# A change to a kernel

A Trainium2 kernel in Tile. Each change is traced through the code before it is run; then its result is given, and at the end why.

## The inputs

From the reference program:

~~~python
D_MODEL = 1024
BATCH = 1
SEQ = 256
DEPTH = 1
D_INNER = D_MODEL
M_WIDTH = D_INNER // 2
M_HEADS = 4
M_HEAD_DIM = M_WIDTH // M_HEADS
H_WIDTH = D_INNER - M_WIDTH
H_GROUPS = 8
HYENA_ORDER = 2
N_DIR = 2
CHUNK = 128
FILTER_EMB = 33
FILTER_HIDDEN = 64
N_SIN = 3
DECAY_TARGET = 1e-2
FAST_DECAY_PCT = 0.3
SLOW_DECAY_PCT = 1.5
D_FF = 4 * D_MODEL
N_GATE = 2 * N_DIR * M_HEADS
EPS = 1e-6
OFF_MQ = 0
OFF_MK = OFF_MQ + M_WIDTH
OFF_HV = OFF_MK + M_WIDTH
OFF_HX1 = OFF_HV + H_WIDTH
OFF_HX2 = OFF_HX1 + H_WIDTH
N_CONV = OFF_HX2 + H_WIDTH
OFF_MV = N_CONV
OFF_MO = OFF_MV + M_WIDTH
OFF_GATE = OFF_MO + M_WIDTH
N_IN = OFF_GATE + N_GATE
MIX_WIDTH = D_MODEL
ATTN_WIDTH = MIX_WIDTH // 2
POOL_WIDTH = MIX_WIDTH - ATTN_WIDTH
N_HEADS = 8
HEAD_DIM = ATTN_WIDTH // N_HEADS
DILATED_BRANCHES = ((128, 1), (512, 4), (2048, 16))
MAX_SPAN = 2048
Q_BLOCK = 128
POOL_WINDOWS = (2, 4, 8, 16)
POOL_GROUP = POOL_WIDTH // len(POOL_WINDOWS)
PEER_HEADS = 8
PEER_NKEYS = 128
N_MOD = 6
def setup_inputs(seed=0):
    out = dict(first_inputs(seed))
    for name, value in second_inputs(seed + 1).items():
        if name != "x":
            out[name + "_2"] = value
    return out
def setup_inputs(seed=0):
    import zlib
    import numpy as np
    out = dict(_drawn_inputs(seed))
    spreads = {}
    factors = {'b_ada_2': 7.25, 'norm1_g_2': 7.321, 'pool_scale_2': 5.168, 'norm2_g_2': 4.818}
    for name, (base, spread) in spreads.items():
        noise = np.random.default_rng([zlib.crc32(name.encode()), seed]).standard_normal(out[name].shape)
        drawn = base * np.exp(spread * noise) if base else spread * noise
        out[name] = __import__('jax').numpy.asarray(drawn.astype(out[name].dtype))
    for name, factor in factors.items():
        out[name] = (out[name] * factor).astype(out[name].dtype)
    return out
~~~

## The kernel

This version passes the check below. Parts that the changes do not touch are left out, as marked.

~~~python
import math
from contextlib import ExitStack
import numpy as np
import concourse.bass as bass
import concourse.tile as tile
from concourse import mybir
F32 = mybir.dt.float32
F32R = mybir.dt.float32r
I32 = mybir.dt.int32
U32 = mybir.dt.uint32
BF = mybir.dt.bfloat16
F16 = mybir.dt.float16
AF = mybir.ActivationFunctionType
OP = mybir.AluOpType
AX = mybir.AxisListType
S = 256
D = 1024
EPS = 1e-6
MAGIC = 12582912.0
RSQRT = (0.6758666038513184, 520012000.0, 1.6168338060379028, 2.0819191932678223, 1.9504718780517578)
NEG = -1e30
GATE = 32768.0
NBLK = 128
LEAD = 33
LAST = 3
SCRATCH = 44
_COLS = {}
def _cols_layout():
    if not _COLS:
        at = 0
        for name, n in (("mix_pre", 8), ("mlp_pre", 8), ("cw0", 20), ("cw1", 20), ("cw2", 20), ("cb", 20),
                        ("ynorm", 8), ("pool_scale", 4), ("c", 8), ("gate_b", 1), ("freq", 3), ("fb", 3)):
            _COLS[name] = (at, at + n)
            at += n
        _COLS["all"] = (0, at)
    return _COLS
CHUNKS = (("conv", 10), ("mv", 2), ("mo", 2), ("wout", 4), ("w1", 16), ("w2", 16),
          ("qkvu", 8), ("wout2", 4), ("wq", 8))
def kernel_body(tc, A, out):
    nc = tc.nc
    V, SC, G, PE = nc.vector, nc.scalar, nc.gpsimd, nc.tensor
    PS = bass.MemoryType.PSUM
# ... lines 43 to 47 left out
    with ExitStack() as top:
        res = top.enter_context(tc.tile_pool(name="res", bufs=1))
        actp = top.enter_context(tc.tile_pool(name="actp", bufs=1))
        tiny = top.enter_context(tc.tile_pool(name="tiny", bufs=2))
        xstack = ExitStack()
        xp = xstack.enter_context(tc.tile_pool(name="xp", bufs=1))
        pacc = top.enter_context(tc.tile_pool(name="pacc", bufs=1, space=PS))
        rings = [3, 0, 0, 0]
        def cycle(i, names):
            rings[i] += 1
            return pacc.tile([128, 512], F32, name=names[rings[i] % len(names)])
        def bank():
            return cycle(1, [f"bank{i}" for i in range(rings[0])])
        def hbank():
            return cycle(2, ("acc0", "acc1"))
        def mbank():
            return cycle(3, ("acc2", "acc3", "bank3"))
        turn = [0]
        def aux():
            turn[0] += 1
            return pacc.tile([128, 512], F32, name=f"acc{turn[0] % 4}")
        x = [xp.tile([128, D], F32, name=f"x{t}") for t in range(2)]
        for t in range(2):
            nc.sync.dma_start(x[t], A["x"][t])
        cols = res.tile([128, colmap["all"][1]], F32, name="cols")
        nc.sync.dma_start(cols, A["cols"])
        cst = res.tile([128, 128], F32, name="cst")
        nc.sync.dma_start(cst, A["ident"])
        def col(name, i):
            a, _ = colmap[name]
            return cols[:, a + i:a + i + 1]
        ident = cst
        ones = res.tile([128, 128], F32, name="ones")
        V.memset(ones, 1.0)
        def rsqrt(dst, ss, n, scale):
            v = tiny.tile([128, 8], F32, name="rs_v")[:, :n]
            t = tiny.tile([128, 8], F32, name="rs_t")[:, :n]
            k, m, c1, c2, c3 = RSQRT
            V.tensor_scalar(v, ss, -k * scale if isinstance(scale, float) else scale, -k * EPS, op0=OP.mult, op1=OP.add)
            V.tensor_scalar(dst.bitcast(I32), v.bitcast(I32), -0.5, m, op0=OP.mult, op1=OP.add)
            def square():
                if n == 1:
                    V.scalar_tensor_tensor(t, dst, v, dst, op0=OP.mult, op1=OP.mult)
                else:
                    V.tensor_mul(t, dst, dst)
                    V.tensor_mul(t, t, v)
            square()
            V.scalar_tensor_tensor(dst, t, c1, dst, op0=OP.add, op1=OP.mult)
            square()
            V.scalar_tensor_tensor(t, t, c2, t, op0=OP.add, op1=OP.mult)
            V.scalar_tensor_tensor(dst, t, c3, dst, op0=OP.add, op1=OP.mult)
        def sum_squares(src, scr):
            ss = tiny.tile([128, 3], F32, name="ss")
            if isinstance(src, (list, tuple)):
                for i in range(2):
                    SC.activation(scr[:, 512 * i:512 * i + 512], src[i], AF.Square, accum_out=ss[:, i:i + 1])
                V.tensor_add(ss[:, 2:3], ss[:, 0:1], ss[:, 1:2])
            else:
                SC.activation(scr, src, AF.Square, accum_out=ss[:, 2:3])
            return ss[:, 2:3]
        def row_rstd(src, scr):
            r = tiny.tile([128, 1], F32, name="rstd")
            rsqrt(r, sum_squares(src, scr), 1, 1.0 / D)
            return r
        def act_tile():
            act_tile.t = actp.tile([128, 8, 2, 256], F32R, name="act")
            return act_tile.t[:, :, 0, :], act_tile.t[:, :, 1, :]
        def transposed(src, hi, lo, scale, ks=range(8)):
            for k in ks:
                if k % 2 == 0:
                    p = bank()
                q = p[:, (k % 2) * 256:(k % 2) * 256 + 256]
                for t in range(2):
                    PE.transpose(q[:, t * 128:t * 128 + 128], src[t][:, k * 128:k * 128 + 128], ident)
                s = scale(k)
                SC.activation(hi[:, k, :], q, AF.Copy, scale=s)
                V.scalar_tensor_tensor(lo[:, k, :], q, s, hi[:, k, :].bitcast(F32), op0=OP.mult, op1=OP.subtract)
        def transposed_tile(src, t, hi, lo, scale, ks=range(8), reverse=False):
            ts = slice(t * 128, t * 128 + 128)
            for k0 in ks[::4]:
                p = bank()
                qs = {k: p[:, k % 4 * 128:k % 4 * 128 + 128] for k in range(k0, k0 + 4)}
                for k, q in qs.items():
                    PE.transpose(q, src[:, k * 128:k * 128 + 128], ident)
                for k, q in qs.items():
                    if reverse:
                        q = q[:, ::-1]
                    SC.activation(hi[:, k, ts], q, AF.Copy, scale=scale(k))
                    V.scalar_tensor_tensor(lo[:, k, ts], q, scale(k), hi[:, k, ts].bitcast(F32), op0=OP.mult,
                                           op1=OP.subtract)
        def bcast(name, t):
            a = A[name]
            nc.sync.dma_start(t, bass.AP(tensor=a.tensor, offset=a.offset, ap=[[0, 128], [1, a.shape[-1]]]))
            return t
        streams = ExitStack()
        raw = streams.enter_context(tc.tile_pool(name="raw", bufs=3, side="right"))
        whl = streams.enter_context(tc.tile_pool(name="whl", bufs=3, side="right"))
        more = ExitStack()
        whl2 = more.enter_context(tc.tile_pool(name="whl2", bufs=2, side="right"))
        ring = [0, [whl] * 3 + [whl2] * 2]
        rawring = [0, [raw] * 3]
        def load(name, i):
            pool = rawring[1][rawring[0] % len(rawring[1])]
            rawring[0] += 1
            r = pool.tile([128, 2048], F32, name="raw")
            nc.sync.dma_start(r, A["ws"][base[name] + i])
            return r
        def split(r, half, eng=V):
            pool = ring[1][ring[0] % len(ring[1])]
            ring[0] += 1
            h = pool.tile([128, 1024], F32R, name="whi")
            l = pool.tile([128, 1024], F32R, name="wlo")
            src = r[:, half * 1024:half * 1024 + 1024]
            SC.copy(h, src)
            eng.tensor_sub(l, src, h.bitcast(F32))
            return h, l
        def chunk(r, eng=(V, V)):
            hs = [split(r, 0, eng[0]), split(r, 1, eng[1])]
            def at(c, n):
                h, l = hs[c // 1024]
                c %= 1024
                return h[:, c:c + n], l[:, c:c + n]
            return at
        def mm3(o, lh, ll, rh, rl, start, stop):
            PE.matmul(o, ll, rh, start=start, stop=False)
            PE.matmul(o, lh, rl, start=False, stop=False)
            PE.matmul(o, lh, rh, start=False, stop=stop)
        def chan_pair(w, act):
            p, (hi, lo) = bank(), act
            for u in range(2):
                for k in range(8):
                    mm3(p[:, u * 256:u * 256 + 256], *w(k * 256 + u * 128, 128), hi[:, k, :], lo[:, k, :],
                        k == 0, k == 7)
            return p[:, :256], p[:, 256:]
        silc = xp.tile([128, 8], F32, name="silc")
        units = [0, 0]
        mods = {}
        g2keep = tc.dram_tile([128, D], F32, name="g2keep")
        def rada():
            units[1] += 1
            return ada.pools[units[1] % len(ada.pools)].tile([128, D], F32, name="rada")
        def ada(n):
            for v, k, r in ada.loaded:
                if k == 0:
                    mods[v] = (pm if v else xp).tile([128, D], F32, name=f"mod{v}")
                    G.memset(mods[v], 0.0)
                    nc.sync.dma_start(mods[v][0:1, :], A["b_ada"][:, v * D:v * D + D])
                tc.keep_in_program_order(SC.activation(r, r, AF.Copy, scale=silc[:, k:k + 1]))
                G.tensor_add(mods[v], mods[v], r)
            ada.loaded = []
            for _ in range(min(n, 48 - units[0])):
                r = rada()
                nc.sync.dma_start(r, A["ada"][units[0]])
                ada.loaded.append((*divmod(units[0], 8), r))
                units[0] += 1
        ada.loaded = []
        def ada_sum(v):
            m = mods[v]
            for n in range(2):
                p = bank()
                PE.matmul(p, ones, m[:, n * 512:n * 512 + 512], start=True, stop=True)
                SC.copy(m[:, n * 512:n * 512 + 512], p)
            if v in (1, 4):
                V.scalar_tensor_tensor(m, m, 1.0, bcast("norm1" if v == 1 else "norm2", rada()), op0=OP.add,
                                       op1=OP.mult)
        with ExitStack() as b1:
            p1 = b1.enter_context(tc.tile_pool(name="p1", bufs=1))
            s1 = b1.enter_context(tc.tile_pool(name="s1", bufs=2))
            yp = b1.enter_context(tc.tile_pool(name="yp", bufs=1))
            pas = ExitStack()
            pa = pas.enter_context(tc.tile_pool(name="pa", bufs=1))
            filt = ExitStack()
            p0 = filt.enter_context(tc.tile_pool(name="p0", bufs=1, side="right"))
            wgate = raw.tile([128, 2048], F32, name="raw")
            nc.sync.dma_start(wgate[:, :1024], A["wg"])
            hn = act_tile()
            scr = [p0.tile([128, D], F32, name=n) for n in ("ev", "od")]
            for t in range(2):
                r = row_rstd(x[t], scr[t])
                V.tensor_scalar(x[t], x[t], r, None, op0=OP.mult)
            transposed(x, hn[0], hn[1], lambda k: col("mix_pre", k))
            g = p1.tile([128, 256], F32, name="g")
            h, l = split(wgate, 0, G)
            p = bank()[:, :256]
            for k in range(8):
                s = slice(k * 128, k * 128 + 128)
                mm3(p, h[:, s], l[:, s], hn[0][:, k, :], hn[1][:, k, :], k == 0, k == 7)
            SC.activation(g, p, AF.Identity, bias=col("gate_b", 0))
            gf, ab, bc, cm, av = (p1.tile([64, 256], F32, name=n) for n in ("gf", "ab", "bc", "cm", "av"))
            V.tensor_copy(gf, g[64:])
            V.scalar_tensor_tensor(ab, gf, -1.0, gf, op0=OP.mult, op1=OP.max)
            SC.activation(ab, ab, AF.Exp, scale=-1.0)
            SC.activation(ab, ab, AF.Ln, bias=1.0)
            tc.keep_in_program_order(SC.activation(silc, cols[:, colmap["c"][0]:colmap["c"][1]], AF.Silu))
            V.scalar_tensor_tensor(gf, gf, 0.0, ab, op0=OP.min, op1=OP.subtract)
            G.memset(bc, 0.0)
            G.memset(cm, 0.0)
            V.tensor_tensor_scan(bc[0:4], gf[0:4], gf[0:4], 0.0, op0=OP.add, op1=OP.bypass)
            V.tensor_tensor_scan(bc[32:36, ::-1], gf[32:36, ::-1], gf[32:36, ::-1], 0.0, op0=OP.add, op1=OP.bypass)
            V.tensor_sub(av, g[:64], bc)
            V.tensor_tensor_scan(cm[0:4], av[0:4], av[0:4], 0.0, op0=OP.max, op1=OP.bypass)
            V.tensor_tensor_scan(cm[32:36, ::-1], av[32:36, ::-1], av[32:36, ::-1], 0.0, op0=OP.max, op1=OP.bypass)
            nm = p1.tile([64, 256], F32, name="ab")
            V.scalar_tensor_tensor(nm, bc, -1.0, cm, op0=OP.mult, op1=OP.subtract)
            V.tensor_scalar(cm, cm, -1.0, None, op0=OP.mult)
            aT = p1.tile([128, 2, 36], F32, name="aT")
            enm = p1.tile([128, 2, 36], F32, name="enm")
            def gate_tokens():
                p = bank()
                for st in range(2):
                    for i, v in enumerate((av, nm)):
                        c = 128 * i + 64 * st
                        PE.transpose(p[:, c:c + 64], v[:, st * 128:st * 128 + 128], ident[:64, :64])
                pv = p[:, :256].rearrange("p (a s r) -> p a s r", a=2, s=2)
                V.tensor_copy(aT, pv[:, 0, :, :36])
                V.tensor_copy(enm, pv[:, 1, :, :36])
            cv = {}
            tok = {}
            order = [("conv", j) for j in (4, 5, 0, 1, 2, 3)] + [("mv", 0), ("mv", 1)]
            order += [("conv", j) for j in range(6, 10)] + [("mo", 0), ("mo", 1)]
            ready = []
            def take(*which):
                for _ in range(2 - len(ready)):
                    if order:
                        ready.append((order[0], chunk(load(*order.pop(0)), (V, G))))
                at, w = ready.pop(0)
                assert at == which
                return w
            def conv_chunk(j):
                later = []
                w = take("conv", j)
                for u, p in enumerate(chan_pair(w, hn)):
                    i = 2 * j + u
                    first = pa.tile([128, 256], F32, name=f"cv{i}") if i < 8 else s1.tile([128, 256], F32, name="cvh")
                    SC.activation(first, p, AF.Identity, scale=col("cw1", i), bias=col("cb", i))
                    V.scalar_tensor_tensor(first[:, 1:], p[:, :255], col("cw0", i), first[:, 1:], op0=OP.mult,
                                           op1=OP.add)
                    if i < 8:
                        cv[i] = first
                        V.scalar_tensor_tensor(first[:, :255], p[:, 1:], col("cw2", i), first[:, :255], op0=OP.mult,
                                               op1=OP.add)
                        SC.activation(first, first, AF.Silu)
                        continue
                    r = s1.tile([128, 256], F32, name="cvr", bufs=4)
                    V.scalar_tensor_tensor(r[:, :128], p[:, 1:129], col("cw2", i), first[:, :128], op0=OP.mult,
                                           op1=OP.add)
                    V.scalar_tensor_tensor(r[:, 255:128:-1], p[:, 129:], col("cw2", i), first[:, 128:255],
                                           op0=OP.mult, op1=OP.add)
                    V.tensor_copy(r[:, 128:129], first[:, 255:])
                    grp, c = divmod(i - 8, 4)
                    if c == 0:
                        tok[grp] = p1.tile([128, 2, 512], F32, name=f"tok{grp % 2}")
                    later.append((grp, c, r))
                def tokens():
                    q = bank()
                    for u, (grp, c, r) in enumerate(later):
                        for t in range(2):
                            PE.transpose(q[:, (2 * u + t) * 128:(2 * u + t) * 128 + 128], r[:, t * 128:t * 128 + 128],
                                         ident)
                    grp, c, _ = later[0]
                    SC.copy(tok[grp][:, :, c * 128:c * 128 + 256].rearrange("p t (u c) -> p u t c", u=2),
                            q.rearrange("p (u t c) -> p u t c", u=2, t=2))
# ... lines 310 to 323 left out
            hyf = p0.tile([64, 256 + 64 * 3 + 2048], F32, name="hyf")
            nc.sync.dma_start(hyf, A["hyf"])
            tok4 = conv_chunk(4)
            masks = p0.tile([128, 256], F32, name="kk")
            nc.sync.dma_start(masks, A["masks"])
            identb = p1.tile([128, 128], BF, name="identb")
            G.tensor_copy(identb, ident)
            maskb = p1.tile([128, 256], BF, name="maskb")
# ... lines 332 to 334 left out
            def sine(i):
                p = hbank()[:64, :256]
                PE.matmul(p, hyf[:, 256 + 64 * i:320 + 64 * i], prev[0], start=True, stop=True)
                arg = p0.tile([64, 256], F32, name="arg")
                V.tensor_scalar(arg, p, col("fb", i)[:64], col("freq", i)[:64], op0=OP.add, op1=OP.mult)
                kk = p0.tile([128, 256], F32, name="kk")[:64]
                V.tensor_scalar(kk, arg, 1.0 / (2 * math.pi), MAGIC, op0=OP.mult, op1=OP.add)
                V.tensor_scalar(kk, kk, -MAGIC, None, op0=OP.add)
                V.scalar_tensor_tensor(arg, kk, -6.28125, arg, op0=OP.mult, op1=OP.add)
                V.scalar_tensor_tensor(arg, kk, -(2 * math.pi - 6.28125), arg, op0=OP.mult, op1=OP.add)
                V.tensor_scalar(arg, arg, 3.1415925, -3.1415925, op0=OP.min, op1=OP.max)
                nh = p0.tile([64, 256], F32, name="nh")
# ... lines 347 to 349 left out
            fdft = p0.tile([128, 512], F32, name="fdft")
            nc.sync.dma_start(fdft, A["fdft"])
            window = p0.tile([128, 1024], F32, name="window")
            nc.sync.dma_start(window, A["window"])
            dft = p1.tile([128, 1024], F32, name="dft")
            nc.sync.dma_start(dft, A["dft"])
            def filters(o):
                ev, od = (p0.tile([128, 2, 512], F32, name=n) for n in ("ev", "od"))
                for t in range(2):
# ... lines 359 to 362 left out
                    kf, kb = (p0.tile([128, 512], F32, name=n) for n in ("kf", "kb"))
# ... lines 364 to 370 left out
                for i, src in enumerate((ev, od)):
# ... lines 372 to 375 left out
                    e = p0.tile([128, 512], F32, name="ek")
                    SC.copy(e, pe)
                    s0, s1_ = spec[o, 0, i], spec[o, 1, i] = [p1.tile([128, 512], F32, name=f"sp{o}{k}{i}")
# ... lines 379 to 399 left out
            pb_ = hy.enter_context(tc.tile_pool(name="pb", bufs=2, side="right"))
            ada.pools = [hy.enter_context(tc.tile_pool(name="ra", bufs=2, side="right"))]
            ada(1)
            def fold(z):
                sd = pb_.tile([128, 2, 512], F32, name="sd")
                V.tensor_add(sd[:, 0], z[:, 0], z[:, 1])
                V.tensor_sub(sd[:, 1], z[:, 0], z[:, 1])
                return sd
            def hyena(o, z):
                sd = fold(z)
                ab_ = pb_.tile([128, 2, 2, 512], F32, name="ab", bufs=1)
                for k in range(2):
# ... lines 412 to 415 left out
                    for i, (ka, kb) in enumerate(((kc, ks), (ks, kc))):
                        t0, t1 = (pb_.tile([128, 512], F32, name=n) for n in ("t0", "t1"))
# ... lines 418 to 428 left out
                yA = pb_.tile([128, 512], F32, name="yA", bufs=1)
                SC.copy(yA, pA)
                zz = pb_.tile([128, 2, 512], F32, name="sd")
# ... lines 432 to 434 left out
            mv = [pa.tile([128, 4, 129], F32, name=f"mv{t}") for t in range(2)]
            mo = [pa.tile([128, 512], F32, name=f"mo{t}") for t in range(2)]
# ... lines 437 to 442 left out
            def mlstm_weights(h):
# ... lines 444 to 448 left out
                for d in range(2):
# ... lines 450 to 453 left out
                    w = pa.tile([128, 384], F32, name="w", bufs=4)
                    for st, (a, b, t0) in enumerate(cols_of):
                        dg = 256 * st
                        PE.matmul(e[:, a:b], sel, cm[:, t0:t0 + b - a], start=True, stop=False)
                        PE.matmul(e[:, dg:dg + 128], identb, maskb[:, 128 * d:128 * d + 128], start=False, stop=True)
                        tc.keep_in_program_order(SC.activation(w[:, a:b], e[:, a:b], AF.Exp, bias=aT[:, st, r:r + 1]))
                        V.scalar_tensor_tensor(w[:, a:b], w[:, a:b], 128 ** -0.5,
                                               sp[:, st * 256 + t0:st * 256 + t0 + b - a], op0=OP.mult, op1=OP.mult)
                    ws.append(w)
                return ws
            def mlstm_heads(h, ws):
                hs = slice(h * 128, h * 128 + 128)
                for d in range(2):
# ... lines 467 to 475 left out
                    den = s1.tile([128, 2], F32, name="den")
# ... lines 477 to 479 left out
                    for t in range(2):
                        if d == 0:
                            SC.activation(yy[t][:, hs], nv[:, t, :128], AF.Copy, scale=den[:, t:t + 1])
                        else:
                            V.scalar_tensor_tensor(yy[t][:, hs], nv[:, t, :128], den[:, t:t + 1], yy[t][:, hs],
                                                   op0=OP.mult, op1=OP.add)
            tc.keep_in_program_order(SC.activation(enm, enm, AF.Exp))
            z = hyena(0, tok[0])
            w0 = mlstm_weights(0)
# ... lines 489 to 511 left out
            for t in range(2):
                V.tensor_mul(z[:, t], z[:, t], tok[2][:, t])
                sq = pb_.tile([128, 512], F32, name="t0")
                SC.activation(sq, z[:, t], AF.Square)
                ss = s1.tile([128, 8], F32, name="hss")
                V.tensor_reduce(ss, sq.rearrange("p (g c) -> p g c", g=8), axis=AX.X, op=OP.add)
                rs = s1.tile([128, 8], F32, name="hrs")
                rsqrt(rs, ss, 8, 1.0 / 64)
                V.tensor_mul(yy[t][:, 512:].rearrange("p (h c) -> p h c", h=8),
                             z[:, t].rearrange("p (h c) -> p h c", h=8), rs[:, :, None].to_broadcast([128, 8, 64]))
            next(gate)
            ada(0)
            yt_ = yp.tile([128, 8, 2, 256], F32R, name="yt")
            yt = (yt_[:, :, 0, :], yt_[:, :, 1, :])
            for t in range(2):
                transposed_tile(yy[t], t, *yt, lambda k: col("ynorm", k), range(4, 8), t == 1)
            for t in range(2):
                hm = yy[t][:, :512]
                V.tensor_mul(hm, hm, mo[t])
                sq = pb_.tile([128, 512], F32, name="t0")
                ss = s1.tile([128, 4], F32, name="gss")
                for h in range(4):
                    hs = slice(h * 128, h * 128 + 128)
                    SC.activation(sq[:, hs], hm[:, hs], AF.Square, accum_out=ss[:, h:h + 1])
                rs = s1.tile([128, 4], F32, name="grs")
                rsqrt(rs, ss, 4, 1.0 / 128)
                V.tensor_mul(hm.rearrange("p (h c) -> p h c", h=4), hm.rearrange("p (h c) -> p h c", h=4),
                             rs[:, :, None].to_broadcast([128, 4, 128]))
                transposed_tile(yy[t], t, *yt, lambda k: col("ynorm", k), range(4))
            hy.close()
            pas.close()
            pe = b1.enter_context(tc.tile_pool(name="pe", bufs=1))
            for t in range(2):
                nc.sync.dma_start(x[t], A["x"][t])
            mid = ExitStack()
            pm = mid.enter_context(tc.tile_pool(name="pm", bufs=1, side="right"))
            xs = [pm.tile([128, D], F32, name=f"xs{t}") for t in range(2)]
            halves = [slice(n * 512, n * 512 + 512) for n in range(2)]
            def out_proj(name, act, order, late, eng=(V, V)):
                acc = [[pacc.tile([128, 512], F32, name=f"acc{2 * t + n}") for n in range(2)] for t in range(2)]
                ws = {}
                def part(c, t):
                    if c not in ws:
                        ws[c] = chunk(load(name, c), eng)
                    s = slice(t * 128, t * 128 + 128)
                    for kk in range(2):
                        for n in range(2):
                            mm3(acc[t][n], act[0][:, 2 * c + kk, s], act[1][:, 2 * c + kk, s],
                                *ws[c](kk * 1024 + n * 512, 512), c == order[0] and kk == 0,
                                c == order[-1] and kk == 1)
                for c in order[:-late]:
                    for t in range(2):
                        part(c, t)
                        yield acc
                for t in range(2):
                    for c in order[-late:]:
                        part(c, t)
                        yield acc
            def sum_halves(src, keep=lambda ins: ins):
                ss = tiny.tile([128, 3], F32, name="ss")
                for n in range(2):
                    junk = pm.tile([128, 512], F32, name="junk", bufs=2)
                    keep(SC.activation(junk, src[n], AF.Square, accum_out=ss[:, n:n + 1]))
                V.tensor_add(ss[:, 2:3], ss[:, 0:1], ss[:, 1:2])
                return ss[:, 2:3]
            def residual(t, acc, gain, lacks=None):
                ss = sum_halves(acc)
                for n, s in enumerate(halves):
                    if lacks is None:
                        V.tensor_mul(xs[t][:, s], acc[n], gain[:, s])
                    else:
                        V.scalar_tensor_tensor(xs[t][:, s], acc[n], lacks[0], gain[:, s], op0=OP.mult, op1=OP.mult)
                r = tiny.tile([128, 1], F32, name="rstd")
                rsqrt(r, ss, 1, 1.0 / D if lacks is None else lacks[1])
                for s in halves:
                    V.scalar_tensor_tensor(x[t][:, s], xs[t][:, s], r, x[t][:, s], op0=OP.mult, op1=OP.add)
            def tok_pairs(ws, act, space):
                turned = {}
                for t in range(2):
                    ts = slice(t * 128, t * 128 + 128)
                    for j, w in enumerate(ws):
                        p = bank()[:, :256]
                        for k in range(8):
                            mm3(p, act[0][:, k, ts], act[1][:, k, ts], *w(k * 256, 256), k == 0, k == 7)
                        turned[j, t] = space(256)
                        SC.copy(turned[j, t], p)
                pairs = []
                for j in range(len(ws)):
                    q = bank()
                    for t in range(2):
                        for u in range(2):
                            PE.transpose(q[:, u * 256 + t * 128:u * 256 + t * 128 + 128],
                                         turned[j, t][:, u * 128:u * 128 + 128], ident)
                    pairs.append((q[:, :256], q[:, 256:]))
                return pairs
            gain = bcast("norm_mix_post", pe.tile([128, D], F32, name="gain"))
            for acc in out_proj("wout", yt, (2, 3, 0, 1), 2):
                pass
            rings[0] = 4
            hm = act_tile()
            for t in range(2):
                residual(t, acc[t], gain)
                if t == 0:
                    ada_sum(0)
                transposed_tile(x[t], t, hm[0], hm[1], lambda k: col("mlp_pre", k))
        with ExitStack() as b2:
            p2 = b2.enter_context(tc.tile_pool(name="p2", bufs=1))
            raw2 = b2.enter_context(tc.tile_pool(name="raw2", bufs=2))
            rawring[1] = [raw] * 3 + [raw2] * 2
            s2 = b2.enter_context(tc.tile_pool(name="s2", bufs=2))
            ada.pools = [b2.enter_context(tc.tile_pool(name="ra", bufs=6))]
            gain = bcast("norm_mlp_post", p2.tile([128, D], F32, name="gain"))
            lacks = []
            def first_rms():
                for t in range(2):
                    r, k = (p2.tile([128, 1], F32, name=f"{n}{t}") for n in ("la", "lk"))
                    rsqrt(r, sum_halves([x[t][:, s] for s in halves], tc.keep_in_program_order), 1, 1.0 / D)
                    V.tensor_mul(r, r, r)
                    V.scalar_tensor_tensor(k, r, -RSQRT[0] / D, r, op0=OP.mult, op1=OP.mult)
                    lacks.append((r, k))
            def relu2(pair):
                hs = []
                for u, p in enumerate(pair):
                    rl = s2.tile([128, 256], F32, name="relu")
                    SC.activation(rl, p, AF.Relu)
                    V.scalar_tensor_tensor(rl, p, 0.0, rl, op0=OP.max, op1=OP.mult)
                    hh = s2.tile([128, 256], F32R, name=f"hh{u}")
                    hl = s2.tile([128, 256], F32R, name=f"hl{u}")
                    SC.copy(hh, rl)
                    V.tensor_sub(hl, rl, hh.bitcast(F32))
                    hs.append((hh, hl))
                return hs
            hs = [relu2(p) for p in tok_pairs([chunk(load("w1", c), (G, G)) for c in range(2)], hm,
                                               lambda n: s2.tile([128, n], F32, name="turned", bufs=4))]
            acc = [[pacc.tile([128, 512], F32, name=f"acc{2 * t + n}") for n in range(2)] for t in range(2)]
            def w2_part(c, w, kk, t):
                s = slice(t * 128, t * 128 + 128)
                for n in range(2):
                    mm3(acc[t][n], hs[c][kk][0][:, s], hs[c][kk][1][:, s], *w(kk * 1024 + n * 512, 512),
                        c == 0 and kk == 0, c == 15 and kk == 1)
            ws2 = {}
            for c in range(16):
                if c == 14:
                    hs.append(relu2(chan_pair(chunk(load("w1", 15)), hm)))
                ws2[c] = chunk(load("w2", c), (V, V) if c else (G, G))
                if 0 < c < 14:
                    hs.append(relu2(chan_pair(chunk(load("w1", c + 1)), hm)))
                if c < 14:
                    for kk in range(2):
                        for t in range(2):
                            w2_part(c, ws2[c], kk, t)
                else:
                    for kk in range(2):
                        w2_part(c, ws2[c], kk, 0)
                if c == 1:
                    first_rms()
                ada(3 if c < 15 else 0)
                if c in (7, 10):
                    ada_sum(c // 3 - 1)
            for c in (14, 15):
                for kk in range(2):
                    w2_part(c, ws2[c], kk, 1)
            def modulated(i, t, h):
                r = tiny.tile([128, 1], F32, name="rstd")
                rsqrt(r, sum_halves([x[t][:, s] for s in halves]), 1, 1.0 / D)
                ts = slice(t * 128, t * 128 + 128)
                for n, s in enumerate(halves):
                    V.scalar_tensor_tensor(xs[t][:, s], x[t][:, s], r, mods[3 * i + 1][:, s], op0=OP.mult, op1=OP.mult)
                    V.tensor_add(xs[t][:, s], xs[t][:, s], mods[3 * i][:, s])
                    p = bank()
                    for k in range(4):
                        PE.transpose(p[:, k * 128:k * 128 + 128], xs[t][:, n * 512 + k * 128:n * 512 + k * 128 + 128],
                                     ident)
                    p = p.rearrange("p (k t) -> p k t", k=4)
                    SC.copy(h[0][:, 4 * n:4 * n + 4, ts], p)
                    V.tensor_sub(h[1][:, 4 * n:4 * n + 4, ts], p, h[0][:, 4 * n:4 * n + 4, ts].bitcast(F32))
            hn = act_tile()
            for t in range(2):
                residual(t, acc[t], gain, lacks[t])
                if t == 0:
                    ada_sum(3)
                    ada_sum(4)
                modulated(0, t, hn)
        rawring[1] = [raw] * 3
        xkeep = [tc.dram_tile([128, D], F32, name=f"xkeep{t}") for t in range(2)]
        with ExitStack() as b3:
            p3 = b3.enter_context(tc.tile_pool(name="p3", bufs=1))
            s3 = b3.enter_context(tc.tile_pool(name="s3", bufs=2))
            dbias = p3.tile([128, 8, 384], F32, name="dbias")
            va = [p3.tile([128, 512], F32, name=f"va{t}") for t in range(2)]
            qk = [p3.tile([128, 256], F32, name=f"qk{i}") for i in range(8)]
            mt = [p3.tile([128, 8, 256], F32R, name="mt_" + n) for n in ("hi", "lo")]
            ps = [bank(), bank()]
            wv = [chunk(load("qkvu", 4 + c), (G, G)) for c in range(2)]
            for t in range(2):
                s = slice(t * 128, t * 128 + 128)
                for k in range(8):
                    mm3(ps[t], hn[0][:, k, s], hn[1][:, k, s], *wv[k // 4](k % 4 * 512, 512), k == 0, k == 7)
                SC.copy(va[t], ps[t])
            nc.sync.dma_start(dbias, A["dbias"])
            icnt = bcast("icnt", p3.tile([128, 1024], F32, name="icnt"))
            poolw = p3.tile([128, 4, 128], F32, name="poolw")
            nc.sync.dma_start(poolw, A["pool_w"])
            rings[0] = 2
            def among(names):
                turn[0] += 1
                return pacc.tile([128, 512], F32, name=names[turn[0] % len(names)])
            def halves_of(j, eng, evac):
                st = {}
                def step(u):
                    if u == 0:
                        st["w"], st["p"] = chunk(load("qkvu", j), eng), bank()
                    p = st["p"][:, u * 256:u * 256 + 256]
                    for k in range(8):
                        mm3(p, *st["w"](k * 256 + u * 128, 128), hn[0][:, k, :], hn[1][:, k, :], k == 0, k == 7)
                    evac(u, p)
                return [lambda: step(0), lambda: step(1)]
            def queries(j, eng):
                return halves_of(j, eng, lambda u, p: SC.copy(qk[2 * j + u], p))
            unit = {}
            def scores(t, hp, names):
                n = 128 * (t + 1)
                sp = [among(names) for _ in range(2)]
                sc = s3.tile([128, 2, 256], F32, name="sc", bufs=4)
                mx = s3.tile([128, 8], F32, name="mx", bufs=4)
                for u in range(2):
                    us = slice(64 * u, 64 * u + 64)
                    PE.matmul(sp[u][:, :n], qk[hp][us, t * 128:t * 128 + 128], qk[4 + hp][us, :n], start=True,
                              stop=True)
                for u in range(2):
                    V.tensor_tensor_reduce(sc[:, u, :n], sp[u][:, :n], dbias[:, 2 * hp + u, 128 * t:128 * t + n],
                                           op0=OP.add, op1=OP.max, scale=1.0, scalar=-3e38, accum_out=mx[:, u:u + 1])
                V.tensor_scalar(mx[:, 2:4], mx[:, 0:2], -0.125, None, op0=OP.mult)
                for u in range(2):
                    SC.activation(sc[:, u, :n], sc[:, u, :n], AF.Exp, scale=0.125, bias=mx[:, 2 + u:3 + u],
                                  accum_out=mx[:, 4 + u:5 + u])
                V.reciprocal(mx[:, 6:8], mx[:, 4:6])
                for u in range(2):
                    V.tensor_scalar(sc[:, u, :n], sc[:, u, :n], mx[:, 6 + u:7 + u], None, op0=OP.mult)
                unit[t, hp] = sc
            def transposes(t, hp, names):
                sc, tp = unit[t, hp], among(names)
                n = t + 1
                for u in range(2):
                    for st in range(n):
                        c = (u * n + st) * 128
                        PE.transpose(tp[:, c:c + 128], sc[:, u, st * 128:st * 128 + 128], ident)
                pT = s3.tile([128, 512], F32, name="pT")
                SC.copy(pT[:, :256 * n], tp[:, :256 * n])
                unit[t, hp] = pT
            def values(t, hp, po):
                pT, n = unit[t, hp], t + 1
                for u in range(2):
                    h = 2 * hp + u
                    o = po[64 * u:64 * u + 64, t * 256 + hp % 2 * 128:t * 256 + hp % 2 * 128 + 128]
                    for st in range(n):
                        c = (u * n + st) * 128
                        PE.matmul(o, va[st][:, h * 64:h * 64 + 64], pT[:, c:c + 128], start=st == 0, stop=st == t)
            def mixed(t, a, po):
                v = po[:, t * 256:t * 256 + 256].rearrange("p (h t) -> p h t", h=2)
                o = [m[:, 2 * a:2 * a + 2, t * 128:t * 128 + 128] for m in mt]
                SC.copy(o[0], v)
                V.tensor_sub(o[1], v, o[0].bitcast(F32))
            md = {}
            def pooling(g, p):
                uu = s3.tile([128, 272], F32, name="uu")
                G.memset(uu[:, :16], 0.0)
                SC.copy(uu[:, 16:], p)
                cur = uu
                for lev in range(g + 1):
                    sh = 1 << lev
                    nx = s3.tile([128, 272], F32, name="win")
                    G.tensor_add(nx[:, 2 * sh - 1:], cur[:, 2 * sh - 1:], cur[:, sh - 1:272 - sh])
                    cur = nx
                md[g] = s3.tile([128, 256], F32, name="md")
                G.tensor_mul(md[g], cur[:, 16:], icnt[:, g * 256:g * 256 + 256])
                G.tensor_sub(md[g], md[g], uu[:, 16:])
            def pooled(g):
                if g % 2 == 0:
                    pooled.p = bank()
                p = pooled.p[:, g % 2 * 256:g % 2 * 256 + 256]
                PE.matmul(p, poolw[:, g, :], md[g], start=True, stop=True)
                SC.activation(mt[0][:, 4 + g, :], p, AF.Copy, scale=col("pool_scale", g))
                V.scalar_tensor_tensor(mt[1][:, 4 + g, :], p, col("pool_scale", g), mt[0][:, 4 + g, :].bitcast(F32),
                                       op0=OP.mult, op1=OP.subtract)
            for j in (0, 2):
                for step in queries(j, (V, G)):
                    step()
# ... lines 800 to 803 left out
            po = [pacc.tile([128, 512], F32, name="acc0"), None]
# ... lines 805 to 826 left out
            ada_sum(5)
            nc.sync.dma_start(g2keep, mods[5])
            rings[0] = 4
            h = act_tile()
            for t in range(2):
                for n, s in enumerate(halves):
                    V.tensor_mul(xs[t][:, s], acc[t][n], mods[2][:, s])
                    V.tensor_add(x[t][:, s], x[t][:, s], xs[t][:, s])
                modulated(1, t, h)
# ... lines 836 to 840 left out
        with ExitStack() as b4:
            lp = b4.enter_context(tc.tile_pool(name="lp", bufs=1))
            wk = b4.enter_context(tc.tile_pool(name="wk", bufs=2))
            ex = b4.enter_context(tc.tile_pool(name="ex", bufs=4))
            exh = b4.enter_context(tc.tile_pool(name="exh", bufs=3))
            wt1 = lp.tile([128, SCRATCH, 256], F32, name="wt1")
            IJ = lp.tile([128, 2, 256], F16, name="IJ")
            GP = lp.tile([128, 2, 256], F16, name="GP")
            iotaj = lp.tile([128, 128, 4], F16, name="iotaj")
# ... lines 850 to 852 left out
            def scratch(n, dtype=F32):
                v = room[0][:, room[1]:room[1] + n]
                room[1] += n
                assert room[1] <= SCRATCH * 256
                return v if dtype is F32 else v.bitcast(dtype)
# ... lines 858 to 864 left out
            def against_keys(j, pair):
                for u, p in enumerate(pair):
                    SC.copy(qts[(2 * j + u) % 4], p)
                def products():
                    for u in range(2):
                        c, sp = 2 * j + u, aux()
                        for t in range(2):
                            PE.matmul(sp[:, t * 128:t * 128 + 128], qts[c % 4][:, t * 128:t * 128 + 128], skT[:, u, :],
                                      start=True, stop=True)
                        for t in (1, 0):
                            SC.copy(key_scores[t][:, c, :], sp[:, t * 128:t * 128 + 128])
                return products
            blocks = {name: A[name].rearrange("(b p) d -> b p d", p=128) for name in ("ut", "v")}
            def stream(name, i, eng):
                r = ex.tile([128, D], F32, name="exr")
                nc.sync.dma_start(r, blocks[name][i])
                h = exh.tile([128, D], F32R, name="exh")
                SC.copy(h, r)
                l = exh.tile([128, D], F32R, name="exl")
                eng.tensor_sub(l, r, h.bitcast(F32))
                return h, l
# ... lines 886 to 895 left out
            wt0 = b4.enter_context(tc.tile_pool(name="wtp", bufs=1)).tile([128, NBLK - SCRATCH, 256], F32, name="wt0")
            wts = ((wt0, 0, NBLK - SCRATCH), (wt1, NBLK - SCRATCH, NBLK))
            def block(i):
                return wt0[:, i, :] if i < NBLK - SCRATCH else wt1[:, i - NBLK + SCRATCH, :]
# ... lines 900 to 905 left out
            def top16(vals, idx, src, n):
                turns[0] += 1
                tmp = tmps[turns[0] % 2]
                V.max(vals[:, 0:8], src)
                V.max_index(idx[:, 0:8], vals[:, 0:8], src)
                V.match_replace(tmp[:, :n], vals[:, 0:8], src, -3e38)
                V.max(vals[:, 8:16], tmp[:, :n])
                V.max_index(idx[:, 8:16], vals[:, 8:16], tmp[:, :n])
            def retrieve(t):
# ... lines 915 to 934 left out
                SC.activation(ge, ge, AF.Exp)
                V.tensor_reduce(z, ge_, axis=AX.X, op=OP.add)
                V.reciprocal(z, z)
                V.tensor_scalar(z, z, GATE, None, op0=OP.mult)
# ... lines 939 to 948 left out
                for u, off in ((0, -12.0), (1, 0.0)):
                    V.scalar_tensor_tensor(d, qf_[:, 2 * u + 1], off, qf_[:, 2 * u], op0=OP.add, op1=OP.subtract)
                    V.tensor_mul(d, d, m)
                    V.tensor_add(ab_[:, u], d, qf_[:, 2 * u])
# ... lines 953 to 970 left out
            def gate_parts(t0, src):
                V.tensor_copy(GP[:, 0, t0:t0 + 128], src)
                V.tensor_sub(gt, src, GP[:, 0, t0:t0 + 128])
                V.tensor_copy(GP[:, 1, t0:t0 + 128], gt)
            gps = ExitStack()
            gp = gps.enter_context(tc.tile_pool(name="gp", bufs=2, side="right"))
            def expert_in(i, eng, n):
# ... lines 978 to 985 left out
                if n:
                    f = wk.tile([128, 256], F32, name="f")[:, :n]
                    SC.activation(f, p[:, :n], AF.Gelu)
                    V.tensor_mul(w[:, :n], w[:, :n], f)
            def scatter(t0, n):
                oij = gp.tile([128, 2, 128, 4], F16, name="oij")
                og = gp.tile([128, 2, 128, 4], F16, name="og")
# ... lines 993 to 1022 left out
            fin_p = b4.enter_context(tc.tile_pool(name="fin", bufs=1, side="right"))
            fin = bcast("final_g", fin_p.tile([128, D], F32, name="fin"))
            g2 = fin_p.tile([128, D], F32, name="g2")
            nc.sync.dma_start(g2, g2keep)
            xt = [fin_p.tile([128, D], F32, name=f"xt{t}") for t in range(2)]
# ... lines 1028 to 1031 left out
            y = [[pacc.tile([128, 512], F32, name=f"acc{2 * a + n}") for n in range(2)] for a in range(2)]
            def gated(i):
                h, l = stream("v", i, V)
                w = ws[:, i % 8]
                SC.copy(w[:, 0], block(i))
                V.tensor_sub(w[:, 1], block(i), w[:, 0].bitcast(F32))
                return h, l, w
            def add_up(i, parts, t, n):
                h, l, w = parts
                ts, s = slice(t * 128, t * 128 + 128), slice(n * 512, n * 512 + 512)
                mm3(y[t][n], w[:, 0, ts], w[:, 1, ts], h[:, s], l[:, s], i == 0, i == NBLK - 1)
# ... lines 1043 to 1052 left out
            for t in range(2):
                o = ex.tile([128, D], F32, name="exr")
# ... lines 1055 to 1060 left out
                r = tiny.tile([128, 1], F32, name="rstd")
                rsqrt(r, ss, 1, 1.0 / D)
                for n, s in enumerate(halves):
                    if n:
                        SC.activation(o[:, s], o[:, s], AF.Copy, scale=r)
                    else:
                        V.tensor_scalar(o[:, s], o[:, s], r, None, op0=OP.mult)
# ... lines 1068 to 1102 left out
def kernel(**inputs):
    import concourse.bacc as _bacc
    from concourse.bass_utils import run_bass_kernel_spmd as _run
    I = {k: np.asarray(v) for k, v in inputs.items()}
    f = np.float32
    def kcols(w, c0, n):
        return w[:, c0:c0 + n].reshape(8, 128, n).transpose(1, 0, 2)
    def krows(w, kk):
        n = w.shape[0] // (128 * kk)
        return list(w.reshape(n, kk, 128, w.shape[1]).transpose(0, 2, 1, 3))
# ... lines 1113 to 1158 left out
    args = {k: nc.dram_tensor("in_" + k, v.shape, mybir.dt.from_np(v.dtype), kind="ExternalInput").ap()
            for k, v in arrays.items()}
    out = nc.dram_tensor("out_0_dram", (1, 256, 1024), F32, kind="ExternalOutput").ap()
# ... lines 1162 to 1166 left out
~~~

## The check

Each version is built for the chip and then run in the instruction-level simulator with its race detector on. The run must end, and the outputs must be finite and agree with the reference within bounds. A version can fail by a data race, a semaphore race, a deadlock, NaN or inf, wrong values, a read of memory that it has not written, or a refusal by the build. The simulator fills memory that was never written with NaN and refuses most reads of bytes that still belong to an earlier tile. Tile gives a tile its slot at its first write; tiles of one tag take their slots in the order in which the code first writes them, while other ready work may be reordered; a deadlock over slots is found when the kernel is built.

## Change 1, to the kernel above

~~~diff
--- before.py
+++ after.py
@@ -192,8 +192,7 @@
                     mods[v] = (pm if v else xp).tile([128, D], F32, name=f"mod{v}")
                     G.memset(mods[v], 0.0)
                     nc.sync.dma_start(mods[v][0:1, :], A["b_ada"][:, v * D:v * D + D])
-                tc.keep_in_program_order(SC.activation(r, r, AF.Copy, scale=silc[:, k:k + 1]))
-                G.tensor_add(mods[v], mods[v], r)
+                G.scalar_tensor_tensor(mods[v], r, silc[:, k:k + 1], mods[v], op0=OP.mult, op1=OP.add)
             ada.loaded = []
             for _ in range(min(n, 48 - units[0])):
                 r = rada()
~~~

### Trace

1. The diff has one hunk, in `ada(n)`.
 - It removes the ScalarE `SC.activation(r, r, AF.Copy, scale=silc[:, k:k + 1])` and its `tc.keep_in_program_order` wrapper.
 - It removes `G.tensor_add(mods[v], mods[v], r)`.
 - It adds `G.scalar_tensor_tensor(mods[v], r, silc[:, k:k + 1], mods[v], op0=OP.mult, op1=OP.add)`.
 - Buffers touched are `r` (tag `rada`, [128, 1024] fp32), `silc` ([128, 8] fp32) and `mods[v]` ([128, 1024] fp32). No PSUM bank, pool size or tag changes.

2. Arithmetic. Before, `r` became r·silc[k], then mods += r. After, the result is (r op0 silc) op1 mods = r·silc[k] + mods. The operand order matches other calls in the kernel, such as `V.scalar_tensor_tensor(first[:, 1:], p[:, :255], col("cw0", i), first[:, 1:], op0=OP.mult, op1=OP.add)`. Rounding stays fp32, so at most a last-bit difference could appear. Does anything read the scaled `r` afterwards? `ada.loaded = []` drops it and the next `rada()` is a new tile, so no reader is lost.

3. First trips. `ada(1)` after opening `ra` with bufs=2 finds `ada.loaded` empty, so no arithmetic is issued. It loads unit 0 as (0, 0, r). The next call with a loaded unit takes v=0, k=0: memset of `mods[0]`, DMA of `b_ada` into row 0, then the new instruction. Does the accumulate read unwritten bytes? `G.memset(mods[v], 0.0)` covers all 128 partitions and 1024 columns, the DMA replaces partition 0, and Tile orders the new read and write of `mods[v]` after both by its access history. This closes as initialised.

4. Who writes `silc[:, k:k + 1]` before the first read? `SC.activation(silc, cols[...], AF.Silu)` is traced in the gate section, well before `ada(1)`. Previously reader and writer were both on ScalarE; now the reader is on GpSimd. That makes a cross-engine dependency, for which Tile emits the semaphore wait because both accesses name the tile. No order rests on ScalarE program order.

5. Middle trip. In b2, `ra` has bufs=6 and `ada(3)` loads three units per c. At c=0 the leftovers are consumed and three loaded; at c=1 those three are consumed and three more loaded. Six slots cover both groups. Is a slot reused while GpSimd still reads it? The release of `r` depends on all its accessors, now the DMA write and one GpSimd read, so a later `sync` DMA into the slot waits for that read. Fewer accessors cannot add a slot cycle.

6. Last trip. At c=15, `ada(0)` loads none. `ada_sum(3)`, `ada_sum(4)` and `ada_sum(5)` then read `mods` by `PE.matmul(p, ones, m[...])`. These are reads of a tile GpSimd wrote, tracked as before with the same final writer engine.

7. In-place chain. Units k=0..7 each read and write `mods[v]` on GpSimd. The Trainium skill's GPSIMD page warns that consecutive Pool instructions are no barrier between different cores. Here every operand spans the same partitions and core k serves 16k..16k+15 of each instruction, so each core rereads only its own bytes. The memset keeps the same mapping. Output and in1 are the identical pattern, so an element is read before it is replaced.

8. Does the missing `keep_in_program_order` strand something? The removed instruction was a ScalarE Copy, which produced nothing else. Remaining kept activations (`silc` Silu, `enm` Exp, the mLSTM Exp) are unchanged. Per the Trainium skill's ScalarE page, copy sits in every table set, so no table state depended on it.

9. Operand legality. GpSimd may not touch PSUM; `r`, `silc` and `mods` come from `xp`, `ra` and `pm`, all SBUF pools. The scalar is a [128, 1] fp32 column, start aligned to 4 bytes. All start at partition 0, so no quadrant question arises. Is `scalar_tensor_tensor` offered for GpSimd? The printed kernel uses it only on `V`; the Trainium skill does not say whether the Pool engine takes this opcode. This remains the one open risk, an H if refused.

10. Left-out lines (between the `hyena` calls and elsewhere) may hold other `ada` calls; they would use the same body. The riskiest new access is GpSimd reading `silc`, closed by the tracked `AF.Silu` write. No race, slot cycle or value change follows from the steps, so the forecast is a pass, with build refusal of the Pool form as the remaining doubt.

Verdict before the run: it passes the check (chance of passing: 66 in 100).

### Result

The version was refused by the build.

~~~text
ValueError: I-1048: Engine Pool is invalid for TensorScalarPtr instruction. Must be DVE. A scalar_tensor_tensor runs only on the Vector engine (DVE), and the compiler refuses the program. Use nc.vector.scalar_tensor_tensor
  line 1162, in kernel: kernel_body(tc, args, out)
  line 489, in kernel_body: ada(2)
  line 195, in ada: G.scalar_tensor_tensor(mods[v], r, silc[:, k:k + 1], mods[v], op0=OP.mult, op1=OP.add)
~~~

## Trying a fix

Step 9 left this open. The refusal I-1048 says a TensorScalarPtr instruction must be on DVE, and names line 195, `G.scalar_tensor_tensor(mods[v], r, silc[:, k:k + 1], ...)`, reached from `ada(2)` at line 489. The repair has to issue that fused form from `V`.

~~~diff
--- before.py
+++ after.py
@@ -193,5 +193,5 @@
                     G.memset(mods[v], 0.0)
                     nc.sync.dma_start(mods[v][0:1, :], A["b_ada"][:, v * D:v * D + D])
-                G.scalar_tensor_tensor(mods[v], r, silc[:, k:k + 1], mods[v], op0=OP.mult, op1=OP.add)
+                V.scalar_tensor_tensor(mods[v], r, silc[:, k:k + 1], mods[v], op0=OP.mult, op1=OP.add)
             ada.loaded = []
             for _ in range(min(n, 48 - units[0])):
~~~

`V` accepts this form elsewhere in the kernel with a column scalar and an in-place output. All operands are fp32 in SBUF from partition 0, and Tile makes the accumulate wait for `G.memset`, the `b_ada` DMA and the `rada` load. No slot, tag or byte total changes. The new risk is that work moved onto the Vector queue shifts the schedule and exposes a slot deadlock; each `r` still has one reader, so that weighs little. Chance of passing: 91 in 100.

The patched version passed the check.

The run confirms that the fused accumulate issued from `V` builds, ends and gives values within bounds; the patched version was not run on a chip. The patch cures the fault for the check and keeps the fusion and the removal of the ScalarE pass. It gives up GpSimd as the engine of the sum, so the Vector queue carries that work. Scaling `r` with `V.tensor_scalar` and keeping `G.tensor_add` would be another mend, untried.

## Why change 1 failed

The rule that decides the case is that `scalar_tensor_tensor` may be issued from the Vector engine alone; it comes from the build's own message. Before the change these lines were protected because the work was split: the scaling was an `SC.activation` on ScalarE and the sum a `G.tensor_add` on GpSimd, two forms that the passing kernel builds with.

On a chip. The build refuses this version, so no program exists and nothing reaches a chip.

The trace in hindsight. Step 9 reached the right place and asked the right question: "Is `scalar_tensor_tensor` offered for GpSimd?" It noted that the kernel uses the op only on `V`, then left the point as "the one open risk", and step 10 forecast a pass.

The printed code pointed the other way. Every other `scalar_tensor_tensor` printed is issued on `V`, while the GpSimd compute calls printed on `G` are `memset`, `tensor_copy`, `tensor_add`, `tensor_sub` and `tensor_mul`. That pattern does not prove the rule, but it made a refusal the weightiest outcome.

Step 2's arithmetic is borne out by the patched version, which issues the same formula from `V` and agrees with the reference. Step 6's "same final writer engine" holds for the change, but not for the patched version, where `V` writes last. Step 7's core mapping for the Pool form was not run, since that form never built.

Step 5 is false on two points. The `ada(0)` printed before `hy.close()` already consumes what is loaded and loads nothing, so at c=0 there are no leftovers to consume. Nor does `ada(3)` load three units at every c. `ada_sum(0)` needs units 0 to 7 consumed before `b2`, and `mods[1]` needs `pm`, which is opened only after that `ada(0)`, so exactly 40 of the 48 units remain. By `min(n, 48 - units[0])`, c=0 to 12 load three each, c=13 loads one and c=14 loads none. Step 8's list of kept activations also omits the `AF.Square` calls that `first_rms` passes through `tc.keep_in_program_order`. None of these slips bears on the refusal.

To carry over. When a change moves an operation to another engine, check that this opcode is accepted on that engine before tracing data or order: by this build's message, `scalar_tensor_tensor` is accepted only on the Vector engine.
